# A change to a kernel

A Trainium2 kernel in raw Bass. Each change is traced through the code before it is run; then its result is given, and at the end why.

## The inputs

From the reference program:

~~~python
D_MODEL = 1024
BATCH = 1
SEQ = 256
DEPTH = 1
A_HEADS = 8
A_HEAD_DIM = 64
A_WIDTH = A_HEADS * A_HEAD_DIM
MOBA_BLOCK = 256
MOBA_TOPK = 3
MOBA_Q_CHUNK = 32
B_HEADS = 8
B_NOPE = 64
B_ROPE = 32
B_V = 64
B_WIDTH = B_HEADS * B_V
Q_LORA = 256
KV_LORA = 128
MLA_Q_BLOCK = 128
PEER_HEADS = 8
PEER_NKEYS = 128
PEER_EXPERTS = PEER_NKEYS * PEER_NKEYS
PEER_HALF = 128
PEER_QDIM = 2 * PEER_HALF
PEER_TOPK = 16
PEER_TOKEN_CHUNK = 128
ROPE_THETA = 10000.0
RMS_EPS = 1e-6
IN_WIDTHS = (A_WIDTH, A_WIDTH, A_WIDTH, Q_LORA, KV_LORA, B_ROPE, D_MODEL, D_MODEL)
IN_TOTAL = 3 * A_WIDTH + Q_LORA + KV_LORA + B_ROPE + 2 * D_MODEL
DEPTH_2 = 2
PLE_DIM = 256
N_EVEN = (DEPTH_2 + 1) // 2
N_ODD = DEPTH_2 // 2
A_WIDTH_2 = D_MODEL // 2
A_GROUPS = 4
A_GROUP_DIM = A_WIDTH_2 // A_GROUPS
A_CHUNK = 128
B_HEADS_2 = 4
B_HEAD_DIM = (D_MODEL // 2) // B_HEADS_2
B_WIDTH_2 = B_HEADS_2 * B_HEAD_DIM
B_CONV = 4
B_CHUNK = 64
C_HEADS = 8
C_HEAD_DIM = D_MODEL // (2 * C_HEADS)
Q_BLOCK = 128
def setup_inputs(seed=0):
    out = dict(first_inputs(seed))
    for name, value in second_inputs(seed + 1).items():
        if name != "x":
            out[name + "_2"] = value
    return out
def setup_inputs(seed=0):
    import zlib
    import numpy as np
    out = dict(_drawn_inputs(seed))
    spreads = {}
    factors = {'mix_norm_g': 7.725,
     'q_norm_g': 8.0,
     'kv_norm_g': 8.0,
     'ffn_norm_g': 26.08,
     'gmlp_v_gain_2': 3.643,
     'gdn_a_log_2': 3.092,
     'attn_q_gain_2': 2.991,
     'attn_k_gain_2': 3.301,
     'diff_lambda_2': 5.582,
     'ln_ple_2': 5.002}
    for name, (base, spread) in spreads.items():
        noise = np.random.default_rng([zlib.crc32(name.encode()), seed]).standard_normal(out[name].shape)
        drawn = base * np.exp(spread * noise) if base else spread * noise
        out[name] = __import__('jax').numpy.asarray(drawn.astype(out[name].dtype))
    for name, factor in factors.items():
        out[name] = (out[name] * factor).astype(out[name].dtype)
    return out
~~~

## The kernel

This version passes the check below. Parts that the changes do not touch are left out, as marked.

~~~python
from contextlib import ExitStack
import math
import numpy as np
import concourse.bass as bass
from concourse import mybir
F32 = mybir.dt.float32
F32R = mybir.dt.float32r
BF16 = mybir.dt.bfloat16
U32 = mybir.dt.uint32
I32 = mybir.dt.int32
ACT = mybir.ActivationFunctionType
ALU = mybir.AluOpType
AX_X = mybir.AxisListType.X
P = 128
SEQ, D = 256, 1024
NT = SEQ // P
KD = D // P
# ... lines 18 to 20 left out
A_H, A_DH = 8, 64
B_H, B_NOPE, B_ROPE, B_V = 8, 64, 32, 64
B_DK = B_NOPE + B_ROPE
Q_LORA, KV_LORA = 256, 128
VC_W = 512 + Q_LORA + KV_LORA + B_ROPE
PE_H, NKEYS, TOPK = 8, 128, 16
G_H, G_DK, G_CH = 4, 128, 64
M_G = 4
# ... lines 29 to 34 left out
RING = 4
# ... lines 36 to 39 left out
R_START, R_QUERY, R_LAST, R_EVEN, R_MLP, R_PLE, R_ODD = 0, 1, 2, 3, (4, 7), (5, 8), 6
# ... lines 41 to 54 left out
R_ALL = R_DT + 4
N_FREQ = A_DH // 2 + B_ROPE // 2
ROWS_OVER = -(-R_ALL // SEQ)
def chunk_plan():
    plan, first = [], {}
    def rows(name, src, blocks, c0, width):
        first[name] = len(plan)
        plan.extend((src, "row", k, c0, width) for k in blocks)
    def cols(name, src, blocks):
        first[name] = len(plan)
        plan.extend((src, "col", n, 0, D) for n in blocks)
# ... lines 66 to 74 stand in the diff
    cols("query", "w_query", range(16))
    cols("u", "expert_u", range(NKEYS))
    rows("v", "expert_v", range(NKEYS), 0, D)
# ... lines 78 to 81 left out
    for layer in range(2):
# ... lines 83 to 87 left out
        for f in range(D_FF // P + 1):
            if f < D_FF // P:
                plan.append((f"w_mlp1_{layer}", "col", f, 0, D))
            if f:
                plan.append((f"w_mlp2_{layer}", "row", f - 1, 0, D))
        rows(f"ple{layer}", f"w_ple_{layer}", range(PLE // P), 0, D)
# ... lines 94 to 100 stand in the diff
QUAD = 4
STEPS = SEQ // QUAD
LOOPED = HALF - 4
# ... lines 104 to 126 left out
def share(semaphore, signals):
    base, shared = 0, {}
    for name, count in signals:
        shared[name] = (semaphore, base)
# ... lines 131 to 154 stand in the diff
                          ("o1", 2)]),
    **share("small_pool", [("l2_r", 1), ("v_mean", 1), ("vb", 1), ("v_r", 1), ("gv", 1), ("kd", 1),
                           ("dec_q", 1), ("zg", 1), ("o_r", 2),
# ... lines 158 to 160 left out
def program(nc, ins, out):
    ctx = ExitStack()
    with ctx:
        base = -(-nc.sbuf_base // 32) * 32
# ... lines 165 to 167 left out
        def sem(name):
            name = SHARED.get(name, (name, 0))[0]
            if name not in sems:
                sems[name] = ctx.enter_context(nc.semaphore(name))
            return sems[name]
        def upto(name, value):
            return value + SHARED.get(name, (name, 0))[1]
        KB = 1024
        BIG, HT, MISC = 48 * KB, 176 * KB, 192 * KB
        w_raw = at("w_raw", 0, [P, RING, 1024])
        w_hi = at("w_hi", 16 * KB, [P, RING, 1024], F32R)
        w_lo = at("w_lo", 32 * KB, [P, RING, 1024], F32R)
        hT_hi = at("hT_hi", HT, [P, KD, SEQ], F32R)
        hT_lo = at("hT_lo", HT + 8 * KB, [P, KD, SEQ], F32R)
# ... lines 182 to 187 left out
        ident = small("ident", [P, P])
# ... lines 189 to 212 left out
        rstd = small("rstd", [P, 2])
# ... lines 214 to 221 left out
        stat = small("stat", [P, 64])
# ... lines 223 to 232 left out
        def big(name, kb, shape, dtype=F32):
            assert kb * KB + 4 * int(np.prod(shape[1:])) <= 128 * KB, name
            return at(name, BIG + int(kb * KB), shape, dtype)
# ... lines 236 to 238 left out
        QK = big("QK", 0, [P, NT, 16, 64])
        VC = big("VC", 8, [P, NT, VC_W])
        GA = big("GA", 16, [P, NT, D])
# ... lines 242 to 247 stand in the diff
        QTB = big("QTB", 64, [P, 2 * B_H, SEQ])
        Sm = big("Sm", 80, [P, 2, 3 * P])
        Pr = big("Pr", 83, [P, 2, 3 * P])
        PT = big("PT", 86, [P, 2, 3 * P])
        Y = big("Y", 90, [P, 2, NT, 8, 64])
        rope_t = big("rope_t", 114, [P, NT, 16, 32])
        rope_u = big("rope_u", 109, [P, NT, 16, 32])
        ang = big("ang", 118, [P, NT, 2, N_FREQ])
        ang_k = big("ang_k", 118.75, [P, NT, 2, N_FREQ])
        CN = big("CN", 106, [P, NT, 384])
        mx = big("mx", 119.5, [P, 16, 2])
# ... lines 259 to 266 stand in the diff
        SC = big("SC", 88, [P, NT, 16, NKEYS])
        tk_s2 = big("tk_s2", 104, [P, 256])
        tk_v = big("tk_v", 105, [P, NT, 16, TOPK])
# ... lines 270 to 281 left out
        rows = big("rows", 0, [P, R_ALL])
# ... lines 283 to 346 left out
        acc = [ctx.enter_context(nc.psum_tensor(f"acc{i}", [P, 512], F32)) for i in range(4)]
        col = [ctx.enter_context(nc.psum_tensor(f"col{i}", [P, 512], F32)) for i in range(2)]
        mb = [ctx.enter_context(nc.psum_tensor(f"mb{i}", [P, 512], F32)) for i in range(2)]
# ... lines 350 to 359 left out
        def have_rstd(eng, which, t=NT - 1):
            eng.wait_ge(sem("rstd"), NT * which + t + 1)
# ... lines 362 to 368 left out
        sp_a, sp_e, sp_u, sp_l, sp_low, sp_sum = (mb[1][:, 8 * i:8 * i + 8] for i in range(6))
        block = ctx.enter_context(nc.Block())
        def src_of(j):
# ... lines 372 to 377 stand in the diff
            if width == VC_W:
                return [(0, 512), (512, VC_W)]
            if width == 520:
# ... lines 381 to 390 left out
        def acc_full(eng, g, bank):
            if bank < 3:
                eng.wait_ge(sem("acc_full"), 3 * GROUPS.index(g) + bank + 1)
            else:
                used(eng, last_of[g])
        def used(eng, j, i=0):
            eng.wait_ge(sem(f"used{j % RING}"), upto(f"used{j % RING}", j // RING + i + 1))
        @block.sync
        def _(sp):
            sp.dma_start(X[:, 0, :], x_dram[:, 0, :]).then_inc(sem("x0_in"), 16)
            sp.dma_start(cols[:, :], ins["cols"]).then_inc(sem("cols_in"), 16)
            def load(j, src=None, i=0):
                s = j % RING
                use = j // RING + i
                if j >= RING:
# ... lines 406 to 413 stand in the diff
                    sp.dma_start(pos_i[:, :], ins["positions"]).then_inc(sem("pos_in"), 16)
                    sp.dma_start(rows_f[:, :], ins["freqs"].to_broadcast([P, N_FREQ])).then_inc(
                        sem("freq_in"), 16)
                if j == FIRST["query"] + 8:
                    sp.wait_ge(sem("ev_wout"), upto("ev_wout", 4))
                    sp.dma_start(x_spill, X[:, :, :]).then_inc(sem("x_spilled"), 16)
                    sp.dma_start(KST[:, :, :], ins["sub_keys"]).then_inc(sem("keys_in"), 16)
                if j == FIRST["zba"]:
                    used(sp, V0 + 1)
                    sp.wait_ge(sem("x_spilled"), 16)
                    sp.dma_start(XB[:, :, :], x_spill).then_inc(sem("x_back"), 16)
                    sp.wait_ge(sem("gate"), STEPS)
                    sp.dma_start(WST[:, :, :], ins["gmlp_w"]).then_inc(sem("wst_in"), 16)
                    sp.wait_ge(sem("W_lo"), ROWS_OVER)
                    sp.dma_start(rows[:, :], ins["rows"].to_broadcast([P, R_ALL])).then_inc(
                        sem("rows_in"), 16)
                if j in LOOPS:
                    with sp.Fori(0, LOOPS[j]) as i:
                        for q in range(4):
                            name, kind, b = PLAN[j + q][:3]
                            n = i * (PLAN[j + 4 + q][2] - b) + b
                            src = ins[name][n] if kind == "col" else ins[name][bass.ds(n * P, P), :]
# ... lines 436 to 440 left out
            for b in range(4):
                t, c = b // 2, slice((b % 2) * 512, (b % 2 + 1) * 512)
                sp.wait_ge(sem("x_ple1"), upto("x_ple1", b + 1))
                sp.dma_start(out_dram[:, t, c], X[:, t, c]).then_inc(sem("stored"), 16)
            sp.wait_ge(sem("stored"), 64)
            sp.wait_ge(sem("x_spilled"), 16)
        @block.tensor
        def _(pe):
            mm = nc.tensor.matmul
# ... lines 450 to 461 stand in the diff
                            pe.wait_ge(sem(freed), upto(freed, 2 * t + n + 1))
                        mm(o, hi(t), w_hi[:, s, a:b], start=first, stop=False)
                        mm(o, hi(t), w_lo[:, s, a:b], start=False, stop=False)
                        m = mm(o, lo(t), w_hi[:, s, a:b], start=False, stop=last)
                        if last and 2 * t + n < 3:
                            m.then_inc(sem("acc_full"), 1)
                m.then_inc(sem(f"used{s}"), 1)
            def row_group(g, freed, hi=None, lo=None, blocks=None, norm=None, before=None,
                          stream=None):
                j0 = FIRST[g]
                hi = hi or (lambda k: lambda t: hT_hi[:, k, t * P:(t + 1) * P])
                lo = lo or (lambda k: lambda t: hT_lo[:, k, t * P:(t + 1) * P])
                count = last_of[g] - j0 + 1
                for k in range(count):
                    b = k if blocks is None else blocks[k]
                    if norm is not None:
# ... lines 478 to 485 stand in the diff
                chunk_in(j, i)
                wh = w_hi[:, s, :].rearrange("p (k n) -> p k n", k=KD)
# ... lines 488 to 495 left out
                m.then_inc(sem(f"used{s}"), 1)
# ... lines 497 to 511 left out
            def block_in(norm, k):
                pe.wait_ge(sem("hT"), KD * norm + k + 1)
            def fills(name, banks, n0=0):
                for b, parts in enumerate(banks):
                    if b + n0 >= 2:
                        pe.wait_ge(sem(name + "_E"), upto(name + "_E", b + n0 - 1))
                    for c, src in parts:
                        rows_, n = src.shape[1], src.shape[0]
                        m = pe.transpose(mb[b % 2][0:rows_, c:c + n], src, ident[:, :])
                    m.then_inc(sem(name + "_T"), 1)
            pe.wait_ge(sem("ident"), 2)
            for b in range(4):
                for t in range(NT):
                    if b == 0:
                        pe.wait_ge(sem("x1_in" if t else "x0_in"), 16)
# ... lines 527 to 559 stand in the diff
                    return QTA[r, u // 2, :], QTA[r, 4 + u // 2, :]
                return QTB[0:B_DK, u - A_H, :], QTB[0:B_DK, u, :]
# ... lines 562 to 567 stand in the diff
                    sem("scores"), 1)
            def causal_fills(u, probs, done, freed):
                if u >= 2:
                    pe.wait_ge(sem(freed), upto(freed, u - 1))
# ... lines 572 to 574 left out
                m.then_inc(sem(done), 1)
            def values(u, pt, v, o, done):
                mm(o(0), pt[:, 0:P], v(0), start=True, stop=True)
                mm(o(1), pt[:, P:2 * P], v(0), start=True, stop=False)
                mm(o(1), pt[:, 2 * P:3 * P], v(1), start=False, stop=True).then_inc(sem(done), 1)
# ... lines 580 to 608 stand in the diff
                         for kk in range(2) for t in range(NT)] for b in range(4)])
            row_group("wout", "ev_br_b", stream="m")
            raw_T(T_QUERY, "ev_wout")
            for n in range(16):
# ... lines 613 to 619 left out
                col_chunk(FIRST["query"] + n, 0, n % 2, norm=T_QUERY if n == 0 else None,
                          hi=hq_hi, lo=hq_lo)
# ... lines 622 to 646 left out
            def v_round(r, first=False, last=False):
                for q in range(4):
                    n = r * 4 + q
                    hi, lo = (W0_hi, W0_lo) if first and q < 2 else (W_hi, W_lo)
                    pe.wait_ge(sem("W_hi"), n + 1)
                    pe.wait_ge(sem("W_lo"), n + 1)
                    row_chunk(V0 + q, r, lambda t: hi[:, q, t * P:(t + 1) * P],
                              lambda t: lo[:, q, t * P:(t + 1) * P],
                              first and q == 0, last and q == 3,
                              second_half=(lambda: pe.wait_ge(sem("u_gated"), STEPS))
# ... lines 657 to 672 left out
            pe.wait_ge(sem("pk_E"), upto("pk_E", 2))
# ... lines 674 to 725 left out
            pe.wait_ge(sem("fT_A"), upto("fT_A", 4))
# ... lines 727 to 857 left out
                pe.wait_ge(sem("aT_E"), upto("aT_E", h + 1))
# ... lines 859 to 881 left out
        def _(act):
            f = nc.scalar.activation
            counts = {}
            def then(ins, name):
                counts[name] = counts.get(name, 0) + 1
                ins.then_inc(sem(name), 1)
                act.wait_ge(sem(name), upto(name, counts[name]))
# ... lines 889 to 896 left out
            def split_to(j):
                while done[0] < min(j, len(PLAN)):
                    split(done[0])
                    done[0] += 1
# ... lines 901 to 912 left out
                      ACT.Copy, scale=gain_of(turn, k)).then_inc(sem("hT_hi"), 1)
                    if first and k == 1:
                        first()
            def evacuate(g, dst, func, ev, which):
                have_rstd(act, which)
                for t in range(NT):
                    for n in range(2):
                        acc_full(act, g, 2 * t + n)
                        o = dst(t, n)
                        f(o, acc[2 * t + n][:, 0:o.shape[1]], func,
                          scale=rstd[:, t:t + 1]).then_inc(sem(ev), 1)
            halves = lambda m: lambda t, n: m[:, t, n * 512:(n + 1) * 512]
            def stream_hi(name, fills=range(4)):
                for b in fills:
                    act.wait_ge(sem(name + "_T"), upto(name + "_T", b + 1))
                    f(hT_hi[:, 2 * b:2 * b + 2, :].rearrange("p k s -> p (k s)"), mb[b % 2][:, :],
                      ACT.Copy).then_inc(sem(name + "_H"), 1)
# ... lines 930 to 941 left out
            act.wait_ge(sem("angles"), upto("angles", 1))
            f(ang[:, :, :, :], ang[:, :, :, :], ACT.Sin).then_inc(sem("trig"), 1)
            split_to(FIRST["ga"] + 4)
            act.wait_ge(sem("ev_vc"), upto("ev_vc", 4))
            for t in range(NT):
                then(f(junk[:, 0, 0:Q_LORA], VC[:, t, 512:512 + Q_LORA], ACT.Square,
                       accum_out=stat[:, t:t + 1]), "css")
                then(f(junk[:, 0, 0:KV_LORA], VC[:, t, 768:768 + KV_LORA], ACT.Square,
                       accum_out=stat[:, 2 + t:3 + t]), "css")
            f(stat[:, 4:6], stat[:, 0:2], ACT.Sqrt, bias=epsc[:, 0:1], scale=1.0 / Q_LORA).then_inc(
# ... lines 952 to 975 stand in the diff
                if u >= 2:
                    act.wait_ge(sem("pT"), upto("pT", u - 1))
                f(Pr[:, u % 2, 0:P], Sm[:, u % 2, 0:P], ACT.Exp, bias=mx[:, u, 0:1], scale=scale,
                  accum_out=sums[:, u, 0:1]).then_inc(sem("exp0"), 1)
                f(Pr[:, u % 2, P:3 * P], Sm[:, u % 2, P:3 * P], ACT.Exp, bias=mx[:, u, 1:2],
# ... lines 981 to 989 stand in the diff
            row_squares("ev_wout", (0,))
            turned(T_QUERY, hq_hi)
            row_squares("ev_wout", (1,))
            have_rstd(act, R_QUERY)
            f(XN[:, 1, :], X[:, 1, :], ACT.Copy, scale=rstd[:, 1:2]).then_inc(sem("xn1"), 1)
            for n in range(16):
# ... lines 996 to 999 left out
                f(QPT[:, n, :], col[n % 2][:, 0:SEQ], ACT.Copy).then_inc(sem("qp"), 1)
            for b in range(8):
                act.wait_ge(sem("scT"), b + 1)
                f(SC[:, b // 4, 4 * (b % 4):4 * (b % 4) + 4, :].rearrange("p a n -> p (a n)"),
                  mb[b % 2][:, :], ACT.Copy, scale=rstd[:, b // 4:b // 4 + 1]).then_inc(sem("sc"), 1)
# ... lines 1005 to 1027 left out
            act.wait_ge(sem("pk_E"), upto("pk_E", 2))
# ... lines 1029 to 1070 left out
            act.wait_ge(sem("sp"), upto("sp", 1))
# ... lines 1072 to 1084 left out
            act.wait_ge(sem("sp"), upto("sp", 2))
# ... lines 1086 to 1134 left out
                  ACT.Copy).then_inc(sem("fT_A"), 1)
# ... lines 1136 to 1245 left out
            def then(ins, name):
                counts[name] = counts.get(name, 0) + 1
                ins.then_inc(sem(name), 1)
                pool.wait_ge(sem(name), upto(name, counts[name]))
# ... lines 1250 to 1313 left out
                        sem("rstd"), 1)
# ... lines 1315 to 1407 left out
        def _(dve):
            v = nc.vector
            counts = {}
            def then(ins, name="dve"):
                counts[name] = counts.get(name, 0) + 1
                ins.then_inc(sem(name), 1)
                dve.wait_ge(sem(name), upto(name, counts[name]))
            def go(ins, name="dve"):
                counts[name] = counts.get(name, 0) + 1
                ins.then_inc(sem(name), 1)
            def over(ap, shape, axis):
                return ap.unsqueeze(axis).to_broadcast(shape)
# ... lines 1420 to 1429 left out
                        dve.wait_ge(sem("hT_hi"), KD * turn + k + 2)
# ... lines 1431 to 1437 left out
            def stream_T(name, fills=range(4)):
                for b in fills:
                    dve.wait_ge(sem(name + "_H"), upto(name + "_H", b + 1))
                    k = slice(2 * b, 2 * b + 2)
                    v.tensor_tensor(hT_lo[:, k, :].rearrange("p k s -> p (k s)"), mb[b % 2][:, :],
                                    hT_hi[:, k, :].bitcast(F32).rearrange("p k s -> p (k s)"),
                                    ALU.subtract).then_inc(sem(name + "_E"), 1)
            def banks(g):
                for t in range(NT):
                    for n in range(2):
                        acc_full(dve, g, 2 * t + n)
                        yield t, n, acc[2 * t + n]
            def evac(g, dst, which=None):
                if which is not None:
                    have_rstd(dve, which)
                for t, n, a in banks(g):
                    o = dst(t, n)
                    if which is None:
                        i = v.tensor_copy(o, a[:, 0:o.shape[1]])
                    else:
                        i = v.tensor_scalar(o, a[:, 0:o.shape[1]], rstd[:, t:t + 1], None, ALU.mult)
                    (then if (t, n) == (1, 1) else go)(i, "ev_" + g)
            def half(m):
                return lambda t, n: m[:, t, n * 512:(n + 1) * 512]
            def residual(g, old=X):
                for t, n, a in banks(g):
# ... lines 1464 to 1469 left out
                    x.then_inc(sem("ev_" + g), 1)
# ... lines 1471 to 1475 left out
            def first_lo():
                dve.wait_ge(sem("hi0"), 1)
                v.tensor_tensor(w_lo[:, 0, :], w_raw[:, 0, :], w_hi[:, 0, :].bitcast(F32),
                                ALU.subtract).then_inc(sem("lo0"), 1)
# ... lines 1480 to 1494 left out
            for turn in TURN:
                then(v.scalar_tensor_tensor(out=a_flat, in0=k_flat, scalar=-turn, in1=a_flat,
                                            op0=ALU.mult, op1=ALU.add))
            then(v.tensor_scalar(ang[:, :, 1, :], ang[:, :, 1, :], math.pi / 2, None, ALU.add))
# ... lines 1499 to 1512 stand in the diff
                for o, x, y in ((tmp[0], x1, cos), (tmp[1], x2, sin), (tmp[2], x2, cos),
                                (tmp[3], x1, sin)):
                    then(v.tensor_tensor(o, x, y, ALU.mult))
                then(v.tensor_tensor(dst1, tmp[0], tmp[1], ALU.subtract))
                then(v.tensor_tensor(dst2, tmp[2], tmp[3], ALU.add), name)
            dve.wait_ge(sem("trig"), upto("trig", 1))
            rotate(QR[:, :, :, 0:32], QR[:, :, :, 32:64], QK[:, :, :, 0:32], QK[:, :, :, 32:64],
# ... lines 1520 to 1549 stand in the diff
                                               ALU.add, ALU.max, top[:, t:t + 1])
                    if t == 0:
                        go(i)
                then(i)
                then(v.tensor_scalar(top, top, -scale, None, ALU.mult), name)
            def branch_out(br):
                dve.wait_ge(sem("exp"), 8 * br + 8)
                then(v.reciprocal(sums[:, 8 * br:8 * br + 8, :], sums[:, 8 * br:8 * br + 8, :]))
# ... lines 1558 to 1564 stand in the diff
            for u in range(A_H + B_H):
                dve.wait_ge(sem("scores"), u + 1)
                if u >= 2:
# ... lines 1568 to 1582 stand in the diff
                go(v.tensor_tensor(M[:, t, c], M[:, t, c], M2[:, t, c], ALU.add), "merged")
            stream_T("m")
            residual("wout")
            turned(T_QUERY, hq_hi, hq_lo)
            have_rstd(dve, R_QUERY, 0)
            v.tensor_scalar(XN[:, 0, :], X[:, 0, :], rstd[:, 0:1], None, ALU.mult).then_inc(
# ... lines 1589 to 1601 left out
            dve.wait_ge(sem("hT"), KD * (T_EXPERTS + 1))
# ... lines 1603 to 1608 left out
            index = index_ps[:, :].rearrange("p (t n a) -> p t n a", t=NT, n=16)
            first = first_ps.rearrange("p (t h a) -> p t h a", t=NT, h=PE_H)
# ... lines 1611 to 1647 left out
            then(v.tensor_copy(i1T[:, :], mb[0][:, SEQ:2 * SEQ]), "pk_E")
            dve.wait_ge(sem("pk_T"), upto("pk_T", 2))
            then(v.tensor_copy(i2T[:, :], mb[1][:, 0:SEQ]), "pk_E")
# ... lines 1651 to 1732 left out
            then(v.tensor_tensor(sp_e, sp_e, sp_x, ALU.min), "sp")
            def softplus():
                dve.wait_ge(sem("sp_exp"), upto("sp_exp", 1))
                then(v.tensor_scalar(sp_u, sp_e, 1.0, None, ALU.add), "sp")
# ... lines 1737 to 2061 left out
    ins = {k: nc.dram_tensor(f"in_{k}", x.shape, mybir.dt.from_np(x.dtype),
                             kind="ExternalInput").ap() for k, x in arrays.items()}
# ... lines 2064 to 2067 left out
~~~

## The check

Each version is built for the chip and then run in the instruction-level simulator with its race detector on. The run must end, and the outputs must be finite and agree with the reference within bounds. A version can fail by a data race, a semaphore race, a deadlock, NaN or inf, wrong values, a read of memory that it has not written, or a refusal by the build. The simulator fills memory that was never written with NaN and refuses most reads of bytes that still belong to an earlier tile.

## Change 1, to the kernel above

~~~diff
--- before.py
+++ after.py
@@ -66,9 +66,11 @@
     rows("qk", "w_in", range(KD), 0, 1024)
     rows("vc", "w_in", range(KD), 1024, VC_W)
     rows("ga", "w_in", range(KD), 1024 + VC_W, 1024)
-    rows("gb", "w_in", range(KD), 2048 + VC_W, 1024)
     rows("qup", "w_q_up", range(2), 0, B_H * B_DK)
     rows("kvup", "w_kv_up", range(1), 0, B_H * (B_NOPE + B_V))
+    first["gb"] = len(plan)
+    plan.extend(("w_in", "pair", b, 2048 + VC_W + 512 * n, D) for n in range(2)
+                for b in range(KD // 2))
     rows("br_a", "w_branch_a", range(4), 0, D)
     rows("br_b", "w_branch_b", range(4), 0, D)
     rows("wout", "w_out", range(KD), 0, D)
@@ -94,7 +96,7 @@
         rows(f"gate{layer}", f"w_gate_{layer}", range(KD), 0, D)
     return plan, first
 PLAN, FIRST = chunk_plan()
-GROUPS = ["qk", "vc", "ga", "gb", "qup", "kvup", "br_a", "br_b", "wout", "v", "zba", "uv", "out_e",
+GROUPS = ["qk", "vc", "ga", "qup", "kvup", "br_a", "br_b", "wout", "v", "zba", "uv", "out_e",
           "mlp0", "ple0", "gate0", "q1", "k1", "v1", "out_o", "mlp1", "ple1", "gate1"]
 U0, V0 = FIRST["u"], FIRST["v"]
 HALF = NKEYS // 2
@@ -131,24 +133,24 @@
         base += count
     return shared
 SHARED = {
-    **share("acc_read_dve", [("ev_" + g, 4) for g in (
+    **share("acc_read_dve", [("ev_" + g, 2 if g == "kvup" else 4) for g in (
         "qk", "vc", "qup", "kvup", "br_a", "br_b", "wout", "v", "out_e", "mlp0", "ple0", "q1", "k1",
         "v1", "out_o", "mlp1", "ple1")]),
     **share("acc_read_act", [("ev_ga", 4), ("ev_gb", 4), ("ev_zba", 2), ("ev_uv", 4), ("ev_gate0", 4),
                              ("ev_gate1", 4)]),
     **share("x_gated", [("x_ple0", 4), ("x_ple1", 4)]),
-    **share("filled", [("c_T", 2), ("qa_T", 4), ("qb_T", 8), ("pT", 16), ("y_T", 4), ("m_T", 4),
+    **share("filled", [("qa_T", 4), ("c_T", 2), ("pT", 16), ("y_T", 2), ("m_T", 4),
                        ("pk_T", 2), ("tok_T", 6), ("fT_T", 8), ("oc_T", 4), ("qk1_T", 8), ("aT", 8),
                        ("o1_T", 4)]),
-    **share("fill_read_dve", [("qb_E", 4), ("y_E", 4), ("m_E", 4), ("pk_E", 2),
+    **share("fill_read_dve", [("qb_E", 8), ("yA_E", 2), ("y_E", 2), ("m_E", 4), ("pk_E", 2),
                               ("tok_E", 6), ("fT_E", 4), ("oc_E", 4), ("qk1_E", 8), ("o1_E", 4)]),
-    **share("fill_read_act", [("qa_E", 4), ("qb_A", 4), ("pT_E", 16), ("fT_A", 4), ("aT_E", 8)]),
-    **share("stream_hi", [("y_H", 4), ("m_H", 4), ("oc_H", 4), ("o1_H", 4)]),
+    **share("fill_read_act", [("qa_E", 4), ("pT_E", 16), ("fT_A", 4), ("aT_E", 8)]),
+    **share("stream_hi", [("yA_H", 2), ("y_H", 2), ("m_H", 4), ("oc_H", 4), ("o1_H", 4)]),
     **share("small_act", [("trig", 1), ("crms", 2), ("best_exp", 1), ("alog", 1), ("sp_exp", 1), ("beta", 1),
                           ("sp_ln", 1), ("l2_ss", 1), ("egc", 1), ("v_ss", 1), ("qd", 1),
                           ("kbe", 1), ("o_ss", 2),
                           ("lam_exp", 1), ("qk_root", 2), ("o1_ss", 4)]),
-    **share("small_dve", [("angles", 1), ("cn", 1), ("rope_a", 1), ("cT", 3), ("rope_q", 1),
+    **share("small_dve", [("angles", 1), ("rope_a", 1), ("cn", 1), ("cT", 3), ("rope_q", 1),
                           ("rope_k", 1), ("rope_b", 2), ("y", 4), ("best", 1), ("picks", 1),
                           ("x_final", 4), ("sp", 2), ("g_ready", 1), ("k_map", 1),
                           ("q_map", 1), ("kb_map", 1), ("kd_factor", 1), ("y0", 1), ("oc", 2), ("lam_dots", 2),
@@ -242,6 +244,8 @@
         GB = big("GB", 24, [P, NT, D])
         QR = big("QR", 32, [P, NT, 16, 64])
         QTA = big("QTA", 40, [P, 8, SEQ])
+        yA_hi = big("yA_hi", 40, [P, 4, SEQ], F32R)
+        yA_lo = big("yA_lo", 44, [P, 4, SEQ], F32R)
         QB = big("QB", 48, [P, NT, B_H, B_DK])
         KF = big("KF", 54, [P, NT, B_H, B_DK])
         VB = big("VB", 60, [P, NT, B_H, B_V])
@@ -259,8 +263,8 @@
         sums = big("sums", 119.625, [P, 16, 2])
         M = big("M", 0, [P, NT, D])
         M2 = big("M2", 32, [P, NT, D])
-        cT_hi = big("cT_hi", 40, [P, 3, SEQ], F32R)
-        cT_lo = big("cT_lo", 43, [P, 3, SEQ], F32R)
+        cT_hi = big("cT_hi", 98, [P, 3, SEQ], F32R)
+        cT_lo = big("cT_lo", 101, [P, 3, SEQ], F32R)
         act_e = big("act_e", 0, [P, NKEYS, SEQ])
         QPT = big("QPT", 64, [P, 16, SEQ])
         KST = big("KST", 80, [P, 16, NKEYS])
@@ -372,6 +376,9 @@
             name, kind, b, c0, width = PLAN[j]
             if kind == "col":
                 return ins[name][b]
+            if kind == "pair":
+                return ins[name][2 * b * P:(2 * b + 2) * P, c0:c0 + 512].rearrange(
+                    "(k p) c -> p k c", p=P)
             return ins[name][b * P:(b + 1) * P, c0:c0 + width]
         def splits_of(j):
             width = PLAN[j][4]
@@ -406,8 +413,10 @@
                     sp.wait_ge(sem(f"hi{s}"), upto(f"hi{s}", use))
                     sp.wait_ge(sem(f"lo{s}"), upto(f"lo{s}", use))
                 width = PLAN[j][4]
-                sp.dma_start(w_raw[:, s, 0:width], src_of(j) if src is None else src).then_inc(
-                    sem(f"raw{s}"), 16)
+                dst = w_raw[:, s, 0:width]
+                if PLAN[j][1] == "pair":
+                    dst = dst.rearrange("p (k c) -> p k c", k=2)
+                sp.dma_start(dst, src_of(j) if src is None else src).then_inc(sem(f"raw{s}"), 16)
             j = 0
             while j < len(PLAN):
                 if j == RING:
@@ -450,12 +459,15 @@
             def chunk_in(j, i=0):
                 pe.wait_ge(sem(f"hi{j % RING}"), upto(f"hi{j % RING}", j // RING + i + 1))
                 pe.wait_ge(sem(f"lo{j % RING}"), upto(f"lo{j % RING}", j // RING + i + 1))
-            def row_chunk(j, i, hi, lo, first, last, freed=None, second_half=None):
+            def row_chunk(j, i, hi, lo, first, last, freed=None, second_half=None, order=range(NT),
+                          t0_freed=None):
                 s = j % RING
                 chunk_in(j, i)
-                for t in range(NT):
+                for t in order:
                     if t and second_half:
                         second_half()
+                    if t == 0 and t0_freed:
+                        pe.wait_ge(sem(t0_freed[0]), upto(*t0_freed))
                     for n, (a, b) in enumerate(splits_of(j)):
                         o = acc[2 * t + n][:, 0:b - a]
                         if first and freed:
@@ -478,8 +490,8 @@
                         block_in(norm, k)
                     if stream and b % 2 == 0:
                         pe.wait_ge(sem(stream + "_E"), upto(stream + "_E", b // 2 + 1))
-                    if before and k == before[0]:
-                        before[1]()
+                    if before and k in before[::2]:
+                        before[before.index(k) + 1]()
                     row_chunk(j0 + k, 0, hi(b), lo(b), k == 0, k == count - 1, freed)
             def col_chunk(j, i, bank, norm=None, hi=hT_hi, lo=hT_lo):
                 s = j % RING
@@ -527,33 +539,22 @@
                     turn_part(T_START, X, t, b)
             row_group("qk", None, norm=T_START)
             row_group("vc", "ev_qk")
-            row_group("ga", "ev_vc")
-            pe.wait_ge(sem("cn"), upto("cn", 1))
-            fills("c", [[(kk * SEQ + t * P, CN[:, t, k * P:(k + 1) * P])
-                         for kk, k in enumerate(ks) for t in range(NT)] for ks in ((0, 1), (2,))])
-            row_group("gb", "ev_ga")
+            def a_maps():
+                pe.wait_ge(sem("rope_a"), upto("rope_a", 1))
+                fills("qa", [[(kk * SEQ + t * P, QR[:, t, 2 * (2 * b + kk):2 * (2 * b + kk) + 2, :]
+                               .rearrange("p h d -> p (h d)")) for kk in range(2) for t in range(NT)]
+                             for b in range(4)])
+            def c_maps():
+                pe.wait_ge(sem("qa_E"), upto("qa_E", 4))
+                pe.wait_ge(sem("cn"), upto("cn", 1))
+                fills("c", [[(kk * SEQ + t * P, CN[:, t, k * P:(k + 1) * P])
+                             for kk, k in enumerate(ks) for t in range(NT)] for ks in ((0, 1), (2,))])
+            row_group("ga", "ev_vc", before=(2, a_maps, 6, c_maps))
             pe.wait_ge(sem("cT"), upto("cT", 3))
-            for g, base, freed in (("qup", 0, "ev_gb"), ("kvup", 2, "ev_qup")):
-                row_group(g, freed,
-                          lambda k, base=base: lambda t: cT_hi[:, base + k, t * P:(t + 1) * P],
-                          lambda k, base=base: lambda t: cT_lo[:, base + k, t * P:(t + 1) * P])
-            pe.wait_ge(sem("rope_a"), upto("rope_a", 1))
-            fills("qa", [[(kk * SEQ + t * P, QR[:, t, 2 * (2 * b + kk):2 * (2 * b + kk) + 2, :]
-                           .rearrange("p h d -> p (h d)")) for kk in range(2) for t in range(NT)]
-                         for b in range(4)])
-            pe.wait_ge(sem("qa_E"), upto("qa_E", 4))
-            pe.wait_ge(sem("rope_b"), upto("rope_b", 2))
-            for b in range(8):
-                if b >= 2:
-                    read = "qb_A" if b % 2 else "qb_E"
-                    pe.wait_ge(sem(read), upto(read, b // 2))
-                for kk in range(2):
-                    for t in range(NT):
-                        m = pe.transpose(mb[b % 2][0:B_DK, kk * SEQ + t * P:kk * SEQ + (t + 1) * P],
-                                         (QB if b < 4 else KF)[:, t, 2 * (b % 4) + kk, :], ident[:, :])
-                m.then_inc(sem("qb_T"), 1)
-            pe.wait_ge(sem("qb_E"), upto("qb_E", 4))
-            pe.wait_ge(sem("qb_A"), upto("qb_A", 4))
+            def from_c(base):
+                return (lambda k: lambda t: cT_hi[:, base + k, t * P:(t + 1) * P],
+                        lambda k: lambda t: cT_lo[:, base + k, t * P:(t + 1) * P])
+            row_group("qup", "ev_ga", *from_c(0))
             def qk_of(u):
                 if u < A_H:
                     r = slice(64 * (u % 2), 64 * (u % 2) + 64)
@@ -562,6 +563,8 @@
             def scores(u):
                 if u >= 2:
                     pe.wait_ge(sem("masked"), u - 1)
+                if u >= A_H and u % 2 == 0:
+                    pe.wait_ge(sem("qb_E"), upto("qb_E", u - A_H + 2))
                 q, k = qk_of(u)
                 mm(col[u % 2][:, 0:P], q[:, 0:P], k[:, 0:P], start=True, stop=True)
                 mm(col[u % 2][:, P:3 * P], q[:, P:2 * P], k, start=True, stop=True).then_inc(
@@ -580,29 +583,89 @@
             def head_values(u):
                 pe.wait_ge(sem("pT_E"), upto("pT_E", u + 1))
                 if u == 0:
-                    pe.wait_ge(sem("ev_kvup"), upto("ev_kvup", 4))
+                    pe.wait_ge(sem("ev_kvup"), upto("ev_kvup", 2))
+                if u == A_H:
+                    pe.wait_ge(sem("y"), upto("y", 2))
                 h = u % 8
                 v = ((lambda kt: VC[:, kt, h * 64:(h + 1) * 64]) if u < A_H else
                      (lambda kt: VB[:, kt, h, :]))
                 values(u, PT[:, u % 2, :], v,
-                       lambda t: acc[2 * (u // 8) + t][:, h * 64:(h + 1) * 64], "pv")
+                       lambda t: acc[t][:, h * 64:(h + 1) * 64], "pv")
+            def b_map(u):
+                b = (u - 4) // 2 + 4 * (u % 2)
+                if b == 0:
+                    pe.wait_ge(sem("rope_q"), upto("rope_q", 1))
+                if b == 4:
+                    pe.wait_ge(sem("rope_b"), upto("rope_b", 2))
+                for kk in range(2):
+                    for t in range(NT):
+                        m = pe.transpose(
+                            mb[(u + 1) % 2][0:B_DK, kk * SEQ + t * P:kk * SEQ + (t + 1) * P],
+                            (QB if b < 4 else KF)[:, t, 2 * (b % 4) + kk, :], ident[:, :])
+                m.then_inc(sem("qb_T"), 1)
+            def y_map(br, b, bank, done):
+                for kk in range(2):
+                    for t in range(NT):
+                        h = 2 * (2 * b + kk)
+                        m = pe.transpose(bank[:, kk * SEQ + t * P:kk * SEQ + (t + 1) * P],
+                                         Y[:, br, t, h:h + 2, :].rearrange("p h d -> p (h d)"),
+                                         ident[:, :])
+                m.then_inc(sem(done), 1)
+            def gate_b(u):
+                j, kk = FIRST["gb"] + u // 2, u % 2
+                s, k = j % RING, 2 * (u // 2 % 4) + u % 2
+                if u == 0:
+                    pe.wait_ge(sem("kv_act"), 2)
+                if kk == 0:
+                    chunk_in(j)
+                w = slice(kk * 512, kk * 512 + 512)
+                for t in range(NT):
+                    if u == 8:
+                        pe.wait_ge(sem("ev_gb"), upto("ev_gb", t + 1))
+                    rows_ = slice(t * P, (t + 1) * P)
+                    mm(acc[2 + t][:, :], hT_hi[:, k, rows_], w_hi[:, s, w], start=u % 8 == 0, stop=False)
+                    mm(acc[2 + t][:, :], hT_hi[:, k, rows_], w_lo[:, s, w], start=False, stop=False)
+                    m = mm(acc[2 + t][:, :], hT_lo[:, k, rows_], w_hi[:, s, w], start=False,
+                           stop=u % 8 == 7)
+                    if u % 8 == 7 and t == 0:
+                        m.then_inc(sem("gb_full"), 1)
+                if kk:
+                    m.then_inc(sem(f"used{s}"), 1)
             scores(0)
             scores(1)
+            row_group("kvup", "ev_qup", *from_c(2))
             for u in range(A_H + B_H):
                 pe.wait_ge(sem("exp"), u + 1)
+                if 5 <= u <= 12:
+                    pe.wait_ge(sem("qb_E"), upto("qb_E", u - 4))
+                if 13 <= u <= 14:
+                    pe.wait_ge(sem("yA_E"), upto("yA_E", u - 12))
                 causal_fills(u, Pr[:, u % 2, :], "pT", "pT_E")
                 if u + 2 < A_H + B_H:
                     scores(u + 2)
                 if u:
                     head_values(u - 1)
+                if 4 <= u <= 11:
+                    b_map(u)
+                if 12 <= u <= 13:
+                    y_map(0, u - 12, mb[(u + 1) % 2], "yA_T")
+                gate_b(u)
             head_values(A_H + B_H - 1)
-            for br in range(2):
-                pe.wait_ge(sem("y"), upto("y", 2 * br + 2))
-                fills("y", [[(kk * SEQ + t * P, Y[:, br, t, 2 * (2 * b + kk):2 * (2 * b + kk) + 2, :]
-                              .rearrange("p h d -> p (h d)")) for kk in range(2) for t in range(NT)]
-                            for b in range(2)], n0=2 * br)
-            row_group("br_a", None, stream="y")
-            row_group("br_b", "ev_br_a", blocks=[4, 5, 6, 7], stream="y")
+            def yb_maps():
+                pe.wait_ge(sem("y"), upto("y", 4))
+                for b in range(2):
+                    y_map(1, b, mb[b], "y_T")
+            pe.wait_ge(sem("yA_E"), upto("yA_E", 2))
+            for k in range(4):
+                if k == 0:
+                    pe.wait_ge(sem("ev_gb"), upto("ev_gb", 4))
+                if k == 2:
+                    yb_maps()
+                row_chunk(FIRST["br_a"] + k, 0, lambda t: yA_hi[:, k, t * P:(t + 1) * P],
+                          lambda t: yA_lo[:, k, t * P:(t + 1) * P], k == 0, k == 3,
+                          order=(1, 0) if k == 0 else range(NT),
+                          t0_freed=("y", 4) if k == 0 else None)
+            row_group("br_b", "ev_br_a", stream="y")
             pe.wait_ge(sem("ev_br_b"), upto("ev_br_b", 4))
             pe.wait_ge(sem("merged"), 4)
             fills("m", [[(kk * SEQ + t * P, M[:, t, (2 * b + kk) * P:(2 * b + kk + 1) * P])
@@ -952,24 +1015,27 @@
                 sem("crms"), 1)
             f(stat[:, 6:8], stat[:, 2:4], ACT.Sqrt, bias=epsc[:, 0:1], scale=1.0 / KV_LORA).then_inc(
                 sem("crms"), 1)
-            split_to(FIRST["gb"] + 4)
-            evacuate("ga", halves(GA), ACT.Sigmoid, "ev_ga", R_START)
-            split_to(FIRST["qup"] + 4)
-            evacuate("gb", halves(GB), ACT.Sigmoid, "ev_gb", R_START)
-            split_to(FIRST["br_a"] + 4)
+            split_to(FIRST["ga"] + 5)
             for b in range(4):
                 act.wait_ge(sem("qa_T"), upto("qa_T", b + 1))
                 f(QTA[:, 2 * b:2 * b + 2, :].rearrange("p a s -> p (a s)"), mb[b % 2][:, :],
                   ACT.Copy).then_inc(sem("qa_E"), 1)
-            for b in range(1, 8, 2):
-                act.wait_ge(sem("qb_T"), upto("qb_T", b + 1))
-                f(QTB[0:B_DK, 2 * b:2 * b + 2, :].rearrange("p a s -> p (a s)"), mb[1][0:B_DK, :],
-                  ACT.Copy).then_inc(sem("qb_A"), 1)
+            split_to(FIRST["qup"] + 3)
+            evacuate("ga", halves(GA), ACT.Sigmoid, "ev_ga", R_START)
+            split_to(FIRST["gb"] + 1)
             def copy_probs(u, dst, full, free, n, signal):
                 act.wait_ge(sem(full), upto(full, n + 1))
                 if n >= 2:
                     act.wait_ge(sem(free), upto(free, n - 1))
                 f(dst[:, n % 2, :], mb[n % 2][:, 0:3 * P], ACT.Copy).then_inc(sem(signal), 1)
+            def gate_b(half):
+                for t in range(NT):
+                    if t == 0:
+                        act.wait_ge(sem("gb_full"), half + 1)
+                    else:
+                        used(act, FIRST["gb"] + 4 * half + 3)
+                    f(GB[:, t, half * 512:(half + 1) * 512], acc[2 + t][:, :], ACT.Copy,
+                      scale=rstd[:, t:t + 1]).then_inc(sem("ev_gb"), 1)
             for u in range(A_H + B_H):
                 scale = (A_DH if u < A_H else B_DK) ** -0.5
                 act.wait_ge(sem("masked"), u + 1)
@@ -981,9 +1047,31 @@
                   scale=scale, accum_out=sums[:, u, 1:2]).then_inc(sem("exp"), 1)
                 if u:
                     copy_probs(u, PT, "pT", "pv", u - 1, "pT_E")
+                if u == 1:
+                    split_to(FIRST["gb"] + 3)
+                    for n in range(2):
+                        acc_full(act, "kvup", 2 + n)
+                        kv = acc[2 + n][:, :].rearrange("p (h d) -> p h d", h=4)
+                        f(KF[:, 1, 4 * n:4 * n + 4, 0:B_NOPE], kv[:, :, 0:B_NOPE], ACT.Copy)
+                        f(VB[:, 1, 4 * n:4 * n + 4, :], kv[:, :, B_NOPE:], ACT.Copy).then_inc(
+                            sem("kv_act"), 1)
+                    split_to(FIRST["gb"] + 4)
+                if u >= 3 and u % 2:
+                    split_to(FIRST["gb"] + 4 + (u - 1) // 2)
+                if u == 8:
+                    gate_b(0)
+                if 12 <= u <= 13:
+                    b = u - 12
+                    act.wait_ge(sem("yA_T"), b + 1)
+                    f(yA_hi[:, 2 * b:2 * b + 2, :].rearrange("p k s -> p (k s)"), mb[(u + 1) % 2][:, :],
+                      ACT.Copy).then_inc(sem("yA_H"), 1)
             copy_probs(0, PT, "pT", "pv", A_H + B_H - 1, "pT_E")
-            stream_hi("y")
+            gate_b(1)
+            split_to(FIRST["br_a"] + 4)
+            stream_hi("y", range(2))
             split_to(FIRST["br_b"] + 4)
+            for t in range(NT):
+                f(GB[:, t, :], GB[:, t, :], ACT.Sigmoid).then_inc(sem("gb_gate"), 1)
             split_to(FIRST["wout"] + 4)
             stream_hi("m")
             split_to(FIRST["query"] + 3)
@@ -1499,14 +1587,6 @@
             then(v.tensor_scalar(a_flat, a_flat, 3.1415925, -3.1415925, ALU.min, ALU.max), "angles")
             evac("qk", lambda t, n: QK[:, t, 8 * n:8 * n + 8, :].rearrange("p h d -> p (h d)"),
                  R_START)
-            evac("vc", lambda t, n: VC[:, t, 512 * n:(512, VC_W)[n]], R_START)
-            dve.wait_ge(sem("crms"), upto("crms", 2))
-            then(v.reciprocal(stat[:, 8:12], stat[:, 4:8]))
-            for t in range(NT):
-                for m, (a, b) in enumerate(((0, Q_LORA), (Q_LORA, Q_LORA + KV_LORA))):
-                    i = v.tensor_scalar(CN[:, t, a:b], VC[:, t, 512 + a:512 + b],
-                                        stat[:, 8 + 2 * m + t:9 + 2 * m + t], None, ALU.mult)
-                    then(i, "cn" if (t, m) == (1, 1) else "dve")
             def rotate(dst1, dst2, x1, x2, shape, axis, f0, f1, tmp, name):
                 cos, sin = (ang[:, :, ph, f0:f1] if axis is None else
                             over(ang[:, :, ph, f0:f1], shape, axis) for ph in (1, 0))
@@ -1520,30 +1600,20 @@
                    [P, NT, 16, 32], 2, 0, 32,
                    [QR[:, :, :, 0:32], rope_t[:, :, :, :], QR[:, :, :, 32:64],
                     rope_u[:, :, :, :]], "rope_a")
+            evac("vc", lambda t, n: VC[:, t, 512 * n:(512, VC_W)[n]], R_START)
+            dve.wait_ge(sem("crms"), upto("crms", 2))
+            then(v.reciprocal(stat[:, 8:12], stat[:, 4:8]))
+            for t in range(NT):
+                for m, (a, b) in enumerate(((0, Q_LORA), (Q_LORA, Q_LORA + KV_LORA))):
+                    i = v.tensor_scalar(CN[:, t, a:b], VC[:, t, 512 + a:512 + b],
+                                        stat[:, 8 + 2 * m + t:9 + 2 * m + t], None, ALU.mult)
+                    then(i, "cn" if (t, m) == (1, 1) else "dve")
             for k in range(3):
                 dve.wait_ge(sem("c_T"), upto("c_T", k // 2 + 1))
                 hi_lo_gain(cT_hi[:, k, :], cT_lo[:, k, :],
                            mb[k // 2][:, (k % 2) * SEQ:(k % 2 + 1) * SEQ],
                            cols[:, C_QN + k:C_QN + k + 1], "cT")
             evac("qup", lambda t, n: QB[:, t, 4 * n:4 * n + 4, :].rearrange("p h d -> p (h d)"))
-            for t, n, a in banks("kvup"):
-                kv = a[:, :].rearrange("p (h d) -> p h d", h=4)
-                then(v.tensor_copy(KF[:, t, 4 * n:4 * n + 4, 0:B_NOPE], kv[:, :, 0:B_NOPE]))
-                then(v.tensor_copy(VB[:, t, 4 * n:4 * n + 4, :], kv[:, :, B_NOPE:]), "ev_kvup")
-            tmp = [rope_t[:, :, 8 * a:8 * a + 8, 16 * b:16 * b + 16] for a in range(2)
-                   for b in range(2)]
-            rotate(QB[:, :, :, 64:80], QB[:, :, :, 80:96], QB[:, :, :, 64:80], QB[:, :, :, 80:96],
-                   [P, NT, 8, 16], 2, 32, 48, tmp, "rope_q")
-            tmp = [rope_t[:, :, a, 0:16] for a in range(6)]
-            rotate(tmp[4], tmp[5], VC[:, :, 896:912], VC[:, :, 912:928], None, None, 32, 48,
-                   tmp[:4], "rope_k")
-            for n in range(2):
-                then(v.tensor_copy(KF[:, :, :, 64 + 16 * n:80 + 16 * n],
-                                   over(tmp[4 + n], [P, NT, 8, 16], 2)), "rope_b")
-            for b in range(0, 8, 2):
-                dve.wait_ge(sem("qb_T"), upto("qb_T", b + 1))
-                then(v.tensor_copy(QTB[0:B_DK, 2 * b:2 * b + 2, :].rearrange("p a s -> p (a s)"),
-                                   mb[0][0:B_DK, :]), "qb_E")
             def masked(dst, src, mask, top, scale, name):
                 for t, (a, b) in enumerate(((0, P), (P, 3 * P))):
                     i = v.tensor_tensor_reduce(dst[:, a:b], src[:, a:b], mask[:, a:b], 1.0, LOWEST,
@@ -1558,7 +1628,7 @@
                 dve.wait_ge(sem("pv"), 8 * br + 8)
                 for t in range(NT):
                     then(v.tensor_tensor(Y[:, br, t, :, :],
-                                         acc[2 * br + t][:, :].rearrange("p (h d) -> p h d", h=8),
+                                         acc[t][:, :].rearrange("p (h d) -> p h d", h=8),
                                          over(sums[:, 8 * br:8 * br + 8, t], [P, 8, 64], 2),
                                          ALU.mult), "y")
             dve.wait_ge(sem("causal"), 3)
@@ -1568,15 +1638,64 @@
                     dve.wait_ge(sem("exp"), u - 1)
                 masked(Sm[:, u % 2, :], col[u % 2], causal, mx[:, u, :],
                        (A_DH if u < A_H else B_DK) ** -0.5, "masked")
-                if u == A_H + 3:
+                if u == 1:
+                    for n in range(2):
+                        acc_full(dve, "kvup", n)
+                        kv = acc[n][:, :].rearrange("p (h d) -> p h d", h=4)
+                        then(v.tensor_copy(KF[:, 0, 4 * n:4 * n + 4, 0:B_NOPE], kv[:, :, 0:B_NOPE]))
+                        then(v.tensor_copy(VB[:, 0, 4 * n:4 * n + 4, :], kv[:, :, B_NOPE:]),
+                             "ev_kvup")
+                if u == 2:
+                    cos, sin = (over(ang[:, :, ph, 32:48], [P, NT, 8, 16], 2) for ph in (1, 0))
+                    q1, q2 = QB[:, :, :, 64:80], QB[:, :, :, 80:96]
+                    k1, k2 = VC[:, :, 896:912], VC[:, :, 912:928]
+                    rq = [rope_t[:, :, 8 * a:8 * a + 8, 16 * b:16 * b + 16] for a in range(2)
+                          for b in range(2)]
+                    rk = [rope_u[:, :, a, 0:16] for a in range(6)]
+                    go(v.tensor_tensor(rq[0], q1, cos, ALU.mult))
+                    go(v.tensor_tensor(rq[1], q2, sin, ALU.mult))
+                if u == 3:
+                    go(v.tensor_tensor(rq[2], q2, cos, ALU.mult))
+                    then(v.tensor_tensor(rq[3], q1, sin, ALU.mult))
+                if u == 4:
+                    go(v.tensor_tensor(q1, rq[0], rq[1], ALU.subtract))
+                    then(v.tensor_tensor(q2, rq[2], rq[3], ALU.add), "rope_q")
+                if u == 5:
+                    kc, ks = ang[:, :, 1, 32:48], ang[:, :, 0, 32:48]
+                    go(v.tensor_tensor(rk[0], k1, kc, ALU.mult))
+                    go(v.tensor_tensor(rk[1], k2, ks, ALU.mult))
+                    go(v.tensor_tensor(rk[2], k2, kc, ALU.mult))
+                    then(v.tensor_tensor(rk[3], k1, ks, ALU.mult))
+                    go(v.tensor_tensor(rk[4], rk[0], rk[1], ALU.subtract))
+                    then(v.tensor_tensor(rk[5], rk[2], rk[3], ALU.add), "rope_k")
+                if u == 6:
+                    dve.wait_ge(sem("dve"), counts["dve"])
+                    for n in range(2):
+                        then(v.tensor_copy(KF[:, :, :, 64 + 16 * n:80 + 16 * n],
+                                           over(rk[4 + n], [P, NT, 8, 16], 2)), "rope_b")
+                if u == A_H + 2:
                     branch_out(0)
+                if 6 <= u <= 13:
+                    b = (u - 6) // 2 + 4 * (u % 2)
+                    dve.wait_ge(sem("qb_T"), u - 5)
+                    then(v.tensor_copy(QTB[0:B_DK, 2 * b:2 * b + 2, :].rearrange("p a s -> p (a s)"),
+                                       mb[(u + 1) % 2][0:B_DK, :]), "qb_E")
+                if 14 <= u <= 15:
+                    b = u - 14
+                    dve.wait_ge(sem("yA_H"), upto("yA_H", b + 1))
+                    v.tensor_tensor(
+                        yA_lo[:, 2 * b:2 * b + 2, :].rearrange("p k s -> p (k s)"), mb[(u + 1) % 2][:, :],
+                        yA_hi[:, 2 * b:2 * b + 2, :].bitcast(F32).rearrange("p k s -> p (k s)"),
+                        ALU.subtract).then_inc(sem("yA_E"), 1)
             branch_out(1)
-            stream_T("y")
+            stream_T("y", range(2))
             for t, n, a in banks("br_a"):
                 c = slice(n * 512, (n + 1) * 512)
                 then(v.tensor_tensor(M[:, t, c], a[:, :], GA[:, t, c], ALU.mult), "ev_br_a")
             for t, n, a in banks("br_b"):
                 c = slice(n * 512, (n + 1) * 512)
+                if n == 0:
+                    dve.wait_ge(sem("gb_gate"), t + 1)
                 v.tensor_tensor(M2[:, t, c], a[:, :], GB[:, t, c], ALU.mult).then_inc(
                     sem("ev_br_b"), 1)
                 dve.wait_ge(sem("ev_br_b"), upto("ev_br_b", 2 * t + n + 1))
~~~

### Trace

1. Hunks in order.
- Plan: `gb` moves behind `kvup` as eight "pair" chunks; `GROUPS` loses `gb`.
- `SHARED`: `ev_kvup` becomes 2, `rope_a` precedes `cn`, `qa_T` precedes `c_T`, `qb_E` is 8, `yA_E`/`yA_H` are new; `qb_T` stands alone.
- Buffers: `yA_hi`/`yA_lo` at 40/44 KB, `cT_hi`/`cT_lo` at 98/101.
- SP: a rearranged source and destination for pairs.
- PE: `row_chunk` gains `order` and `t0_freed`; `before` takes several hooks; `qa` and `c` maps go inside `ga`; `b_map`, `y_map` and `gate_b` go inside the head loop; both branches use `acc[0..1]`.
- ACT: `qa` copies earlier, half of `kvup`, `gate_b`, `yA_hi`, late Sigmoid on `GB`.
- DVE: the rest of `kvup`, rope in slices, `QTB` copies, `yA_lo`, the `gb_gate` wait.

2. Pair chunks. Source rows 2b·128 to (2b+2)·128, 512 columns, become `p k c`; the destination is 1024 wide seen as 2×512. `gate_b(u)` takes chunk `gb + u//2`, half `u%2`, and k = `2*(u//2%4)+u%2`: u=0 gives 0, u=7 gives 7, u=8 gives chunk 4 (n=1, b=0) and k=0, u=15 gives 7. Columns go to `half*512`. Data and weights agree.

3. Does dropping `gb` from `GROUPS` skew `acc_full`? `gate_b` increments `gb_full` instead. The row groups now run qk, vc, ga, qup, kvup, br_a, which is the list's order. `br_a` reverses t only at k=0; its last chunk keeps banks 0, 1, 2 in order. How `last_of` is computed is left out; `gb` remains in `FIRST`.

4. Shared counts. DVE issues rope_a, cn, cT×3, rope_q (u=4), rope_k (5), rope_b×2 (6), y: the listed order. `qb_E` fires 8 times (u=6..13), then `yA_E` twice, then `y_E` twice. PE fires qa_T 4, c_T 2, pT 16, y_T 2. ACT fires ev_ga 4, ev_gb 4; yA_H 2, y_H 2. `ev_kvup` fires once per bank, 2. All bases hold.

5. Early order. DVE now waits for `trig` before evacuating vc. ACT posts `trig` after `angles` and before its `ev_vc` wait, so no cycle shows in the printed lines. In `ga`, ACT has split up to ga+4 before waiting for `qa_T`. PE's hook at k=2 needs only `rope_a`, already past by `ev_vc`. Chunks ga+5 onward follow the four `qa` copies. At k=6 `c_maps` waits `qa_E` 4, freeing both mb banks; `cn` depends on `crms`, posted earlier. PE then waits `cT` 3. This part runs through.

6. Head loop start. PE iteration 0: `exp` 1, causal fills, `scores(2)`, then `gate_b(0)` waits `kv_act` 2. ACT at u=1 needs `masked` 2 (`scores(1)` was issued before kvup) and `pT` 1, posted before `gate_b(0)`. It then splits gb+1 and gb+2, whose slots qup freed, and reads `acc[2..3]`. DVE at u=1 reads `acc[0..1]`, and `head_values(0)` waits `ev_kvup` 2. No cycle, and the readers own disjoint banks.

7. ACT's KF copy carries no increment, only the VB copy after it. Could PE transpose KF early? The Trainium skill's PSUM page calls the ScalarE queue strict FIFO and says an engine-attached increment fires on instruction completion. The later VB copy's increment thus stands behind the KF copy, and PE passes `kv_act` 2 at iteration 0, long before `b_map(5)`.

8. mb banks. `b_map(u)` writes `mb[(u+1)%2]`, last holding the fill of u-1. `head_values(u-1)` just before waits `pT_E` u, so that copy is over. `b_map(4)` uses mb[1]; DVE at u=6 reads `mb[7%2]`, the same bank; PE iteration 5 waits `qb_E` 1 before filling mb[1]. Middle: `b_map(8)` uses mb[1], DVE u=10 reads mb[1], iteration 9 waits `qb_E` 5. Last: `b_map(11)` uses mb[0], DVE u=13, iteration 12 waits 8. `yA` at 12 uses mb[1], ACT u=12 and DVE u=14 read mb[1], iteration 13 waits `yA_E` 1; at 13 it is mb[0], DVE u=15, iteration 14 waits 2.

9. Do these waits deadlock? Iteration 9 needs DVE u=10, which needs `scores(10)` (iteration 8), `exp` 9, and in `branch_out(0)` `pv` 8, from `head_values(7)` in iteration 8; `qb_T` 5 comes from `b_map(8)`. Only then does iteration 9 reach `head_values(8)` and `y` 2, already posted. Iteration 14 needs DVE u=15: `scores(15)` is issued at 13, `yA_H` 2 follows from `y_map` at 13. The chain advances.

10. Head maps. b runs 0,4,1,5,2,6,3,7 on both PE and DVE. `scores(8)` waits `qb_E` 2, covering QTB 0-1 and 8-9; `scores(14)` waits 8. `b_map(5)` waits `rope_b` 2, DVE u=6, before that iteration's copy. RAW inside the rope slices: `rq[3]` is a `then`, whose wait covers the earlier `go` increments; `rk[4]` is covered by `dve.wait_ge(sem("dve"), counts["dve"])`.

11. `gate_b` accumulation spans iterations 0-7 in `acc[2..3]`; head values touch only `acc[0..1]`, so no `first_mm` clears another group's open bits. At u=8 PE waits `ev_gb` t+1; ACT at u=8 waits `gb_full` 1 or `used` of gb+3, both from iteration 7. Splits: u=3 takes gb+4 (slot freed at iteration 1), u=9 gb+7 (iteration 7), u=15 br_a+2 (iteration 13).

12. Memory. yA (40-48) replaces QTA, last read by `scores(7)`; ACT at u=12 has `masked` 13. cT (98-104) starts where Y (8 KB from 90) ends, and CN starts at 106. Other holders of that range are in left-out lines.

13. Tail. `br_a` k=0 writes `acc[2..3]` after `ev_gb` 4 and `acc[0..1]` after `y` 4. `yb_maps` finds both mb banks read (`pT_E` 16, `yA_E` 2). ACT overwrites hT_hi after `y_T`, behind PE's last gate matmul. The in-place Sigmoid reads ACT's own GB copies with no direct wait: is that RAW open? ACT first waits `y_T`, which PE posts after waiting `ev_gb` 4, so the copies have completed. DVE waits `gb_gate` before reading GB.

14. Weighing: no fault found. The riskiest new access is `b_map` sharing mb with the probability fills, closed by `pe.wait_ge(sem("qb_E"), upto("qb_E", u - 4))` and the `pT_E` wait. Residual risk lies in left-out lines: Pool's order, `last_of`, and tenants of 98-104 KB. A pass is expected.

Verdict before the run: it passes the check (chance of passing: 83 in 100).

### Result

The version passed the check. It also gave the right result on a Trainium2 chip.

## Why change 1 passed

A near version read memory that it had not written, or went out of bounds:

~~~text
RuntimeError: Attempt to read data for sbuf tensor QTA_100 (id: 57) accessed memory that's potentially conflicting with
  - cT_hi_120 (line 168, 
~~~

From that version to this one:

~~~diff
--- before.py
+++ after.py
@@ -264,6 +264,6 @@
         M = big("M", 0, [P, NT, D])
         M2 = big("M2", 32, [P, NT, D])
-        cT_hi = big("cT_hi", 40, [P, 3, SEQ], F32R)
-        cT_lo = big("cT_lo", 43, [P, 3, SEQ], F32R)
+        cT_hi = big("cT_hi", 98, [P, 3, SEQ], F32R)
+        cT_lo = big("cT_lo", 101, [P, 3, SEQ], F32R)
         act_e = big("act_e", 0, [P, NKEYS, SEQ])
         QPT = big("QPT", 64, [P, 16, SEQ])
~~~

The place that could most easily have broken is the reuse of 40 to 48 KB inside the BIG region. `QTA` is `[P, 8, SEQ]` in F32, 8 KB from 40. The change moves the `qa` fills ahead of the `c` fills, so ACT now writes `QTA` during `ga`, and DVE writes `cT_hi` and `cT_lo` after that, while `scores(0)` to `scores(7)` still have to read `QTA`. Before the change the order was the reverse: `row_group` for `qup` and `kvup` had read `cT_hi` before the `qa` fills began, so sharing 40 to 46 KB was safe.

The lines that keep it right are `cT_hi = big("cT_hi", 98, ...)` and `cT_lo = big("cT_lo", 101, ...)`: 3 KB each, 98 to 104. `Y` at 90 is 8 KB and ends at 98; `CN` starts at 106.

The near version differs only in leaving the pair at 40 and 43. Its message names a read of `QTA_100` conflicting with `cT_hi_120`: likely a `scores` matmul reading what `cT_hi` had overwritten. The rule that decides it, that a read of one tensor's bytes is refused where they conflict with another tensor, comes from the message and the stated check. `yA_hi` and `yA_lo` reuse 40 to 48 only after `scores(7)`; ACT at u=12 has waited for `masked` 13.

The trace in hindsight. Step 12 decided it, though briefly: it checked the new place of `cT_hi` but did not say that the old place would now collide with `QTA`; step 14 named the `mb` sharing as riskiest. Two false steps. Step 5: "PE's hook at k=2 needs only `rope_a`" is false as worded, since `fills` also waits for `qa_E` before its third and fourth banks; ACT can post those, because it needs only chunk ga+4, whose slot k=0 freed, so the conclusion stands. Step 12: "cT (98-104) starts where Y (8 KB from 90) ends" holds, but "Other holders of that range are in left-out lines" is false as worded: `act_e`, 128 KB from 0, and `SC` at 88 are printed, and `SC`, 16 KB to 104, holds that range later, when the queries are scored. The pass settles the doubts about Pool's order and tenants of 98-104 in the simulator; steps 3 and 14 rested on unseen `last_of`.

To carry over. When a change swaps the order of two stages whose buffers share an address range, recheck each overlap: the buffer now written first must have had its last read before the other is written, or one of them must move.
